# A change to a kernel

A Trainium2 kernel in Tile. Each change is traced through the code before it is run; then its result is given, and at the end why.

## The inputs

From the reference program:

~~~python
D_MODEL = 1024
BATCH = 1
SEQ = 512
DEPTH = 2
A_HEADS = 4
A_HEAD_DIM = 64
A_WIDTH = A_HEADS * 2 * A_HEAD_DIM
Q_BLOCK = 128
B_WIDTH = 512
B_GROUPS = 4
B_GROUP_DIM = B_WIDTH // B_GROUPS
B_CHUNK = 128
C_HEADS = 8
C_HEAD_DIM = 64
C_WIDTH = C_HEADS * C_HEAD_DIM
C_PATTERNS = ((128, 1), (512, 4), (2048, 16))
C_BLOCK = 128
N_BRANCH = 3
BRANCH_WIDTH = 512
IN_COLS = 4 * A_WIDTH + 3 * B_WIDTH + 4 * C_WIDTH + N_BRANCH * D_MODEL
ROPE_THETA = 500000.0
ROPE_FRAC = 4
EPS = 1e-6
kernel_name = 'hybrid_diffattn_sgu_dilated_gated_merge'
_drawn_inputs = setup_inputs
def setup_inputs(seed: int = 0) -> dict:
    key = jax.random.key(seed)
    ks = jax.random.split(key, 16)
    f32 = jnp.float32
    x = jax.random.normal(ks[0], (BATCH, SEQ, D_MODEL), f32)
    positions = jnp.broadcast_to(jnp.arange(SEQ, dtype=jnp.int32)[None, :], (BATCH, SEQ))
    norm_g = 1.0 + 0.05 * jax.random.normal(ks[1], (DEPTH, D_MODEL), f32)
    w_in = jax.random.normal(ks[2], (DEPTH, D_MODEL, IN_COLS), f32) * D_MODEL ** -0.5
    lam_q1 = 0.1 * jax.random.normal(ks[3], (DEPTH, A_HEAD_DIM), f32)
    lam_k1 = 0.1 * jax.random.normal(ks[4], (DEPTH, A_HEAD_DIM), f32)
    lam_q2 = 0.1 * jax.random.normal(ks[5], (DEPTH, A_HEAD_DIM), f32)
    lam_k2 = 0.1 * jax.random.normal(ks[6], (DEPTH, A_HEAD_DIM), f32)
    subln_g = 1.0 + 0.05 * jax.random.normal(ks[7], (DEPTH, 2 * A_HEAD_DIM), f32)
    sgu_ln_g = 1.0 + 0.05 * jax.random.normal(ks[8], (DEPTH, B_WIDTH), f32)
    sgu_ln_b = 0.02 * jax.random.normal(ks[9], (DEPTH, B_WIDTH), f32)
    sgu_w = jax.random.normal(ks[10], (DEPTH, B_GROUPS, B_CHUNK, B_CHUNK), f32) * B_CHUNK ** -0.5
    sgu_b = 1.0 + 0.1 * jax.random.normal(ks[11], (DEPTH, B_GROUPS, B_CHUNK), f32)
    w_branch = jax.random.normal(ks[12], (DEPTH, N_BRANCH, BRANCH_WIDTH, D_MODEL), f32) * BRANCH_WIDTH ** -0.5
    w_out = jax.random.normal(ks[13], (DEPTH, D_MODEL, D_MODEL), f32) * (2.0 * D_MODEL) ** -0.5
    final_g = 1.0 + 0.05 * jax.random.normal(ks[14], (D_MODEL,), f32)
    return {'x': x, 'positions': positions, 'norm_g': norm_g, 'w_in': w_in,
            'lam_q1': lam_q1, 'lam_k1': lam_k1, 'lam_q2': lam_q2, 'lam_k2': lam_k2,
            'subln_g': subln_g, 'sgu_ln_g': sgu_ln_g, 'sgu_ln_b': sgu_ln_b,
            'sgu_w': sgu_w, 'sgu_b': sgu_b, 'w_branch': w_branch, 'w_out': w_out,
            'final_g': final_g}
def setup_inputs(seed=0):
    import zlib
    import numpy as np
    out = dict(_drawn_inputs(seed))
    spreads = {}
    factors = {'lam_q1': 2.984,
     'lam_k1': 3.338,
     'lam_q2': 3.522,
     'subln_g': 4.694,
     'sgu_ln_g': 8.0,
     'sgu_ln_b': 28.677,
     'sgu_b': 2.706}
    for name, (base, spread) in spreads.items():
        noise = np.random.default_rng([zlib.crc32(name.encode()), seed]).standard_normal(out[name].shape)
        drawn = base * np.exp(spread * noise) if base else spread * noise
        out[name] = __import__('jax').numpy.asarray(drawn.astype(out[name].dtype))
    for name, factor in factors.items():
        out[name] = (out[name] * factor).astype(out[name].dtype)
    return out
~~~

## The kernel

This version passes the check below.

~~~python
import math
from functools import partial
from contextlib import ExitStack, contextmanager
import concourse.bass as bass
import concourse.tile as tile
from concourse import mybir
from concourse._compat import with_exitstack
from concourse.masks import make_identity
F32 = mybir.dt.float32
F32R = mybir.dt.float32r
BF16 = mybir.dt.bfloat16
I32 = mybir.dt.int32
AF = mybir.ActivationFunctionType
ALU = mybir.AluOpType
AX = mybir.AxisListType
PSUM = bass.MemoryType.PSUM
P = 128
D = 1024
S = 512
DEPTH = 2
KC = D // P
EPS = 1e-6
BIG = 3.0e38
GELU_C = math.sqrt(2.0 / math.pi)
C_AQ, C_AK, C_AV, C_AZ = 0, 512, 1024, 1536
C_U, C_VB, C_BZ = 2048, 2560, 3072
C_CQ, C_CK, C_CV, C_CZ = 3584, 4096, 4608, 5120
C_GL = 5632
BR_A, BR_B, BR_C = 0, 1, 2
RAWB = 2
PRIO = 300
LOMOD = 5
FIRST_G = 32
FILLS = 25
STEPS = ((0, 1), (2,), (3,))
PAIRS = (("q", 0, "k", 0), ("z", 0, "q", 1), ("k", 1, "z", 1), ("q", 2, "k", 2), ("z", 2, "q", 3), ("k", 3, "z", 3))
NEEDS = ((0,), (1, 2), (3,), (4, 5))
NEEDS_Z = (1, 2, 4, 5)
EIGHT = {("pp", br, i) for br in (BR_A, BR_C) for i in range(6) if (br, i) != (BR_C, 5)}
EIGHT |= {("bz2", 0), ("bz2", 2), ("gl2", BR_B, 0)}
def plan():
    start = [("vb",), ("val", BR_A), ("val", BR_C), ("mix",), ("pp", BR_A, 0)]
    a = [("pp", BR_A, 1), ("pp", BR_A, 2), ("u2", 0)] + [("pp", BR_A, i) for i in range(3, 6)] + [("vbn",), ("u2", 2), ("bz2", 0), ("pp", BR_C, 0)]
    c = [("pp", BR_C, i) for i in range(1, 6)] + [("bz2", 2)]
    gl = [("gl2", n, d) for d in (0, 2, 4, 6) for n in (BR_B, BR_A, BR_C)]
    pb = [("pb", n, d) for d in (0, 2, 4, 6) for n in (BR_B, BR_A, BR_C)]
    end = gl[:1] + [("after", "C"), ("sgu",)] + gl[1:2]
    for i in range(12):
        end += [pb[i], ("pb", pb[i][1], pb[i][2] + 1)] + gl[i + 2 : i + 3]
    return start + a + [("after", "A")] + c + end + [("out",)]
COLS = {BR_A: (C_AQ, C_AK, C_AV, C_AZ), BR_C: (C_CQ, C_CK, C_CV, C_CZ)}
def pair_units(it, a, b):
    return [("T", a), ("T", b)] if it in EIGHT else [("S", a, b)]
def item_units(it):
    kind = it[0]
    if kind in ("vb", "val"):
        c = C_VB if kind == "vb" else C_AV if it[1] == BR_A else C_CV
        return [("M", c, k) for k in range(4)]
    if kind in ("u2", "bz2"):
        c = C_U if kind == "u2" else C_BZ
        return pair_units(it, c + it[1] * P, c + it[1] * P + P)
    if kind == "pp":
        cols = dict(zip("qkvz", COLS[it[1]]))
        a, i, b, j = PAIRS[it[2]]
        c = cols[a] + i * P, cols[b] + j * P
        return pair_units(it, *c)
    if kind == "gl2":
        c = C_GL + it[1] * D + it[2] * P
        return pair_units(it, c, c + P)
    if kind == "pb":
        return [("B", it[1], it[2] // 2)] if it[2] % 2 == 0 else []
    if kind == "out":
        return [("O", e) for e in range(8)]
    return []
GROUPS = [u for it in plan() for u in item_units(it)]
UNITS = [u for g in GROUPS for u in ([("T", g[1]), ("T", g[2])] if g[0] == "S" else [g])]
NU = len(UNITS)
NSLOT = 6
@with_exitstack
def hybrid_kernel(ctx: ExitStack, tc, xT, posr, wpack, tabs, cvec, pvec, rvec, lamv, sguw, outT):
    nc = tc.nc
    V, A, G, T = nc.vector, nc.scalar, nc.gpsimd, nc.tensor
    SE = (G, V, G, G)
    def pool(name, bufs=1, **kw):
        return ctx.enter_context(tc.tile_pool(name=name, bufs=bufs, **kw))
    const = pool("const")
    wp = pool("wp")
    per = pool("per")
    att = pool("att")
    tmp = pool("tmp")
    sm = pool("sm", bufs=4)
    dr = pool("dr", space=bass.MemoryType.DRAM)
    pj_p = pool("pj", bufs=2, space=PSUM)
    s_p = pool("s", bufs=2, space=PSUM)
    to_p = pool("to", bufs=4, space=PSUM)
    def t2k(tag, bufs=2, dt=F32, name=None):
        return tmp.tile([P, S], dt, tag=tag, bufs=bufs, name=name or tag)
    def t4k(tag, bufs, dt=F32, name=None):
        return att.tile([P, 2, S], dt, tag=tag, bufs=bufs, name=name or tag)
    def ps_pj():
        return pj_p.tile([P, S], F32, tag="pj", name="ps_pj")
    def ps_s():
        return s_p.tile([P, S], F32, tag="s", name="ps_s")
    def ps_to():
        return to_p.tile([P, S], F32, tag="to", name="ps_to")
    raws, slots = {}, []
    newest = [None, None]
    @contextmanager
    def behind_weights():
        with tc.issue_after(newest[0]), tc.issue_after(newest[1]):
            yield
    made, used, loaded, split_up = [0], [0], [0], [0]
    def load():
        while loaded[0] < min(split_up[0] + RAWB, NU * DEPTH):
            raws[loaded[0]] = raw = wp.tile([P, 1024], F32, tag="raw", bufs=RAWB, name="raw")
            nc.sync.dma_start(out=raw, in_=wpack[loaded[0]])
            loaded[0] += 1
    def load_half(u, i):
        if i == 0:
            raws[u] = wp.tile([P, 1024], F32, tag="raw", bufs=RAWB, name="raw")
            loaded[0] += 1
        nc.sync.dma_start(out=raws[u][:, i * S : i * S + S], in_=wpack[u, :, i * S : i * S + S])
    def slot(src, dst=None):
        if dst is None:
            made[0] += 1
            hi = wp.tile([P, S], F32R, tag="whi", bufs=NSLOT, name="whi")
            lo = wp.tile([P, S], F32R, tag="wlo", bufs=NSLOT - 1, name="wlo")
        else:
            hi, lo = dst
        on_g = made[0] % LOMOD == 0 and made[0] > FIRST_G
        with tc.high_priority(offset=PRIO):
            newest[0] = A.activation(out=hi, in_=src, func=AF.Copy).ins
            r = (G if on_g else V).tensor_tensor(out=lo, in0=src, in1=hi.bitcast(F32), op=ALU.subtract)
            if not on_g:
                newest[1] = r.ins
        slots.append((hi, lo))
    def weights():
        for l in range(DEPTH):
            for g in GROUPS:
                u = split_up[0]
                load()
                if g[0] == "S":
                    r1, r2 = raws.pop(u), raws.pop(u + 1)
                    a11, a12, a21, a22 = r1[:, :S], r1[:, S:], r2[:, :S], r2[:, S:]
                    t12, t34 = t4k("pr", 2, name="t12"), t4k("pr", 2, name="t34")
                    s1, s2, s3, s4 = t12[:, 0, :], t12[:, 1, :], t34[:, 0, :], t34[:, 1, :]
                    slot(a11)
                    yield
                    slot(a12)
                    yield
                    slot(a22)
                    with tc.high_priority(offset=PRIO):
                        SE[0].tensor_tensor(out=s1, in0=a21, in1=a22, op=ALU.add)
                        SE[1].tensor_tensor(out=s2, in0=s1, in1=a11, op=ALU.subtract)
                        SE[2].tensor_tensor(out=s3, in0=a11, in1=a21, op=ALU.subtract)
                        SE[3].tensor_tensor(out=s4, in0=a12, in1=s2, op=ALU.subtract)
                    split_up[0] += 2
                    load()
                    yield
                    for src in (s2, s3, s1, s4):
                        slot(src)
                        yield
                    continue
                raw = raws.pop(u)
                for i in range(2):
                    dst = None
                    if g[0] == "O" and g[1] >= KC // 2 and l == DEPTH - 1:
                        k = 2 * g[1] + i - KC
                        dst = xh[:, k, :], xl[:, k, :]
                    slot(raw[:, i * S : i * S + S], dst)
                    if i == 1:
                        split_up[0] += 1
                        load()
                    yield
    wgen = weights()
    def ahead(n=NSLOT):
        while made[0] - used[0] < n:
            if next(wgen, 0) == 0:
                return
    def take(n):
        while len(slots) < n:
            next(wgen)
        out = slots[:n]
        del slots[:n]
        return out
    def spent(n):
        used[0] += n
        ahead()
    one = const.tile([P, 1], F32, name="one")
    V.memset(one, 1.0)
    A.activation(out=one, in_=one, func=AF.Copy)
    pv = const.tile([P, 42], F32, name="pv")
    nc.scalar.dma_start(out=pv, in_=pvec)
    ng = pv[:, 0:16].rearrange("p (l k) -> p l k", l=DEPTH)
    fg = pv[:, 16:24]
    ln = pv[:, 26:42].rearrange("p (l i g) -> p l i g", l=DEPTH, i=2)
    cv = const.tile([P, 12], F32, name="cv")
    posi = const.tile([P, 32], I32, name="posi")
    tab = const.tile([P, 2, S], F32, name="tab")
    xh = per.tile([P, KC, S], F32R, name="xh")
    xl = per.tile([P, KC, S], F32R, name="xl")
    mh = per.tile([P, 4, 4, 256], F32R, name="mh")
    ml = per.tile([P, 4, 4, 256], F32R, name="ml")
    class X:
        def __init__(self, first=False):
            self.first = first
            self.h = att.tile([P, KC, S], F32R, tag="vs", name="xuh")
            self.l = []
            self.f = []
            self.ss = t2k("ob", name="ssum")
        def raw(self, kc):
            if kc % 2 == 0:
                self.f.append(t4k(("pth", "ptl")[kc // 4], 3, name="xf"))
            return self.f[kc // 2][:, kc % 2, :]
        def take(self, kc, l):
            xf = self.f[kc // 2][:, kc % 2, :]
            if kc % 2 == 0:
                self.l.append(t4k(("kh", "q")[kc // 4], 2, F32R, name="xul"))
            xl_ = self.l[kc // 2][:, kc % 2, :]
            A.activation(out=self.h[:, kc, :], in_=xf, func=AF.Copy, scale=ng[:, l, kc : kc + 1])
            V.scalar_tensor_tensor(
                out=xl_, in0=xf, scalar=ng[:, l, kc : kc + 1], in1=self.h[:, kc, :].bitcast(F32), op0=ALU.mult,
                op1=ALU.subtract,
            )
            self.square(kc)
        def square(self, kc, c=slice(0, S), part=False):
            xf = self.f[kc // 2][:, kc % 2, c]
            if kc == 0:
                A.activation(out=self.ss[:, c], in_=xf, func=AF.Square)
            else:
                sq = t2k("t1", name="sq")
                A.activation(out=sq[:, c], in_=xf, func=AF.Square)
                if part and kc == KC - 1:
                    self.sq = sq
                    return
                (V if kc == KC - 1 or self.first or c.start else G).tensor_tensor(out=self.ss[:, c], in0=self.ss[:, c], in1=sq[:, c], op=ALU.add)
        def pair(self, kc):
            return self.h[:, kc, :], self.l[kc // 2][:, kc % 2, :]
    x0 = X(True)
    for kc in range(KC):
        nc.sync.dma_start(out=x0.raw(kc), in_=xT[kc])
        if kc < 4:
            load_half(kc // 2, kc % 2)
    ident = const.tile([P, P], F32, name="ident")
    make_identity(nc, ident)
    ones = const.tile([P, P], F32, name="ones")
    V.memset(ones, 1.0)
    mhalf = const.tile([P, 4], F32, name="mhalf")
    V.memset(mhalf, -0.5)
    cosr = const.tile([P, S], F32, name="cosr")
    sinr = const.tile([P, S], F32, name="sinr")
    neglam = const.tile([P, DEPTH], F32, name="neglam")
    sg = const.tile([P, DEPTH], F32, name="sg")
    def tables():
        nc.scalar.dma_start(out=cv, in_=cvec)
        nc.scalar.dma_start(out=posi, in_=posr)
        G.memset(cosr, 1.0)
        G.memset(sinr, 0.0)
        r32 = t2k("ob", name="r32")
        hl = sm.tile([P, 2, 32], F32R, tag="r32", bufs=1, name="r32r")
        t, k = (t2k("sh", name="turn")[:, :320] for _ in range(2))
        ang, turns, kk, sn, nsn, cs, m = (r32[:, 32 * i : 32 * i + 32] for i in range(7))
        M0, M1 = 1.5 * 2.0**23, 1.5 * 2.0**35
        V.tensor_copy(out=ang, in_=posi)
        V.tensor_scalar(out=ang, in0=ang, scalar1=cv[:, 0:1], scalar2=None, op0=ALU.mult)
        V.tensor_copy(out=hl[:, 0, :], in_=ang)
        V.tensor_tensor(out=hl[:, 1, :], in0=ang, in1=hl[:, 0, :].bitcast(F32), op=ALU.subtract)
        def frac(t, k, mg):
            G.tensor_scalar(out=k, in0=t, scalar1=mg, scalar2=mg, op0=ALU.add, op1=ALU.subtract)
            G.tensor_tensor(out=t, in0=t, in1=k, op=ALU.subtract)
        G.tensor_tensor(
            out=t.rearrange("p (a j c) -> p a j c", a=2, j=5),
            in0=hl.bitcast(F32).unsqueeze(2).to_broadcast([P, 2, 5, 32]),
            in1=cv[:, 2:12].rearrange("p (a j) -> p a j", a=2).unsqueeze(3).to_broadcast([P, 2, 5, 32]), op=ALU.mult,
        )
        frac(t, k, M1)
        frac(t, k, M0)
        V.tensor_reduce(out=turns, in_=t.rearrange("p (i c) -> p c i", i=10), axis=AX.X, op=ALU.add)
        frac(turns, kk, M0)
        A.activation(out=sn, in_=turns, func=AF.Sin, scale=2.0 * math.pi)
        G.tensor_scalar(out=nsn, in0=sn, scalar1=-1.0, scalar2=None, op0=ALU.mult)
        V.scalar_tensor_tensor(out=m, in0=turns, scalar=-1.0, in1=turns, op0=ALU.mult, op1=ALU.max)
        A.activation(out=cs, in_=m, func=AF.Sin, scale=-2.0 * math.pi, bias=cv[:, 1:2])
        trig = dr.tile([3, 8, S], F32, name="trig")
        for i, t in enumerate((cs, nsn, sn)):
            nc.sync.dma_start(out=trig[i].rearrange("f (g j) -> (f g) j", j=32), in_=t)
        for b in (0, 64):
            for r in (0, 8):
                nc.sync.dma_start(out=cosr[b + r : b + r + 8, :], in_=trig[0])
                nc.sync.dma_start(out=sinr[b + r : b + r + 8, :], in_=trig[1 + r // 8])
    def lambdas():
        nc.sync.dma_start(out=tab, in_=tabs)
        lam_in = t2k("z", 5, name="lam_in")
        nc.sync.dma_start(out=lam_in, in_=lamv.partition_broadcast(P))
        l4 = lam_in.rearrange("p (l q t d) -> p l q t d", l=DEPTH, q=2, t=2)
        lp = t2k("z", 5, name="lp")
        lpv = lp[:, : DEPTH * 2 * 64].rearrange("p (l q d) -> p l q d", l=DEPTH, q=2)
        le = const.tile([P, DEPTH * 2], F32, name="le")
        lam_init = [0.8 - 0.6 * math.exp(-0.3 * l) for l in range(DEPTH)]
        for l in range(DEPTH):
            V.tensor_tensor(out=lpv[:, l], in0=l4[:, l, :, 0, :], in1=l4[:, l, :, 1, :], op=ALU.mult)
            V.tensor_reduce(out=le[:, 2 * l : 2 * l + 2], in_=lpv[:, l], axis=AX.X, op=ALU.add)
        A.activation(out=le, in_=le, func=AF.Exp)
        for l in range(DEPTH):
            nl = neglam[:, l : l + 1]
            V.tensor_tensor(out=nl, in0=le[:, 2 * l + 1 : 2 * l + 2], in1=le[:, 2 * l : 2 * l + 1], op=ALU.subtract)
            V.tensor_scalar(out=nl, in0=nl, scalar1=-lam_init[l], scalar2=None, op0=ALU.add)
            V.tensor_scalar(
                out=sg[:, l : l + 1], in0=pv[:, 24 + l : 25 + l], scalar1=0.5 * (1.0 - lam_init[l]), scalar2=None,
                op0=ALU.mult,
            )
    tables()
    for kc in range(KC):
        x0.take(kc, 0)
        if kc % 2 == 1:
            ahead(min(NSLOT, kc + 1))
    ahead()
    def rms_sum(sqs):
        n = sqs[0].shape[-1] // P
        ps = ps_s()
        for b in range(n):
            for i, sq in enumerate(sqs):
                T.matmul(
                    ps[:, b : b + 1], lhsT=sq[:, b * P : (b + 1) * P], rhs=ones[:, 0:1], start=i == 0,
                    stop=i == len(sqs) - 1,
                )
        ro = sm.tile([P, 4], F32, tag="ro", name="ro")[:, :n]
        V.tensor_scalar(out=ro, in0=ps[:, :n], scalar1=1.0 / D, scalar2=EPS, op0=ALU.mult, op1=ALU.add)
        rp = sm.tile([P, 4], F32, tag="rp", bufs=2, name="rp")[:, :n]
        G.tensor_tensor(out=rp, in0=ro, in1=mhalf[:, :n], op=ALU.pow)
        return rp
    def rms_spread(rp):
        n = rp.shape[-1]
        dg = t2k("ob", name="dg")[:, : n * P]
        V.tensor_tensor(
            out=dg.rearrange("p (b j) -> p b j", b=n), in0=ident.unsqueeze(1).to_broadcast([P, n, P]),
            in1=rp.unsqueeze(2).to_broadcast([P, n, P]), op=ALU.mult,
        )
        bc = ps_s()[:, : n * P]
        T.matmul(bc, lhsT=ones, rhs=dg, start=True, stop=True)
        return bc
    def mm3(ps, wh, wl, mh, ml, first, last):
        T.matmul(ps, lhsT=wh, rhs=mh, start=first, stop=False)
        T.matmul(ps, lhsT=wh, rhs=ml, start=False, stop=False)
        T.matmul(ps, lhsT=wl, rhs=mh, start=False, stop=last)
    def split(dst_h, dst_l, src, e=V):
        A.activation(out=dst_h, in_=src, func=AF.Copy)
        e.tensor_tensor(out=dst_l, in0=src, in1=dst_h.bitcast(F32), op=ALU.subtract)
    def proj_T(ps, src):
        for i, (wh, wl) in enumerate(take(2)):
            wh, wl = (w.rearrange("p (k c) -> p k c", k=4) for w in (wh, wl))
            for k in range(4):
                kc = 4 * i + k
                mm3(ps, wh[:, k, :], wl[:, k, :], *src(kc), kc == 0, kc == KC - 1)
                if k == 3:
                    spent(1)
                yield 0.65
    def proj_M(banks, src, at):
        for k2 in range(4):
            for i, (wh, wl) in enumerate(take(2)):
                kc = 2 * k2 + i
                mh_, ml_ = src(kc)
                for tb in range(4):
                    ts = slice(tb * P, (tb + 1) * P)
                    T.matmul(banks[tb], lhsT=mh_[:, ts], rhs=wh, start=kc == 0, stop=False)
                    T.matmul(banks[tb], lhsT=ml_[:, ts], rhs=wh, start=False, stop=False)
                    T.matmul(banks[tb], lhsT=mh_[:, ts], rhs=wl, start=False, stop=kc == KC - 1)
                    if tb == 3:
                        spent(1)
                    yield 0.65
                if kc in at:
                    at[kc]()
    def xs(kc):
        return xh[:, kc, :], xl[:, kc, :]
    swap = list(range(8, 16)) + list(range(0, 8)) + list(range(16, 32))
    def rope(z, out):
        sh = t2k("ob", name="rsh")
        V.stream_shuffle(out=sh, in_=z, mask=swap)
        V.tensor_tensor(out=out, in0=z, in1=cosr, op=ALU.mult)
        G.tensor_tensor(out=sh, in0=sh, in1=sinr, op=ALU.mult)
        G.tensor_tensor(out=out, in0=out, in1=sh, op=ALU.add)
        return out
    def silu2(ps, z=None):
        if z is None:
            z = t2k("z", 5)
        th = t2k("z", 5, name="th")
        A.activation(out=th, in_=ps, func=AF.Tanh, scale=0.5)
        V.scalar_tensor_tensor(out=z, in0=th, scalar=1.0, in1=ps, op0=ALU.add, op1=ALU.mult)
        return z
    def gelu2(z, out):
        n = z.shape[-1]
        w = t2k("t1", name="gw")[:, :n]
        th = t2k("z", 5, name="gth")[:, :n]
        A.activation(out=w, in_=z, func=AF.Square)
        V.scalar_tensor_tensor(out=w, in0=w, scalar=1.0 / 0.044715, in1=z, op0=ALU.add, op1=ALU.mult)
        A.activation(out=th, in_=w, func=AF.Tanh, scale=0.044715 * GELU_C)
        V.scalar_tensor_tensor(out=out, in0=th, scalar=1.0, in1=z, op0=ALU.add, op1=ALU.mult)
    HALF = (slice(0, 64), slice(64, 128))
    LT, RT = slice(0, 256), slice(256, 512)
    def mixes(blocks):
        for h in range(2):
            b11, b12, b21, b22 = blocks(h)
            def t2(tag, bufs=2):
                return t2k(tag, bufs, name="tm").rearrange("p (k c) -> p k c", k=2)
            m1, m2, m3, m4 = t2("t1"), t2("ob"), t2("sh"), t2("z", 5)
            V.tensor_tensor(out=m1, in0=b12, in1=b11, op=ALU.subtract)
            G.tensor_tensor(out=m3, in0=b22, in1=b12, op=ALU.subtract)
            V.tensor_tensor(out=m2, in0=b22, in1=m1, op=ALU.subtract)
            G.tensor_tensor(out=m4, in0=b21, in1=m2, op=ALU.subtract)
            for i, m in enumerate((m1, m2, m3, m4)):
                split(mh[:, i, 2 * h : 2 * h + 2, :], ml[:, i, 2 * h : 2 * h + 2, :], m)
    def seven(bank=ps_to):
        def prod(src):
            ((wh, wl),) = take(1)
            wh, wl = (w.rearrange("p (k c) -> p k c", k=4) for w in (wh, wl))
            ps = bank()[:, :256]
            for k in range(4):
                mm3(ps, wh[:, k, :], wl[:, k, :], *src(k), k == 0, k == 3)
                if k == 3:
                    spent(1)
                yield 0.325
            return ps
        def quarter(i, c):
            return lambda k: (xh[:, 4 * i + k, c], xl[:, 4 * i + k, c])
        def mixed(i):
            return lambda k: (mh[:, i, k, :], ml[:, i, k, :])
        z1, z2 = (t2k("z", 5, name="zs") for _ in range(2))
        ea, eb = t2k("sh", name="ea"), t2k("t1", name="eb")
        e1, e2, e3, e4 = ea[:, LT], ea[:, RT], eb[:, LT], eb[:, RT]
        def add(out, ps, o, e=V):
            e.tensor_tensor(out=out, in0=ps, in1=o, op=ALU.add)
        p = yield from prod(quarter(0, LT))
        A.activation(out=e1, in_=p, func=AF.Copy)
        p = yield from prod(quarter(1, LT))
        add(z1[:, LT], p, e1)
        p = yield from prod(mixed(3))
        A.activation(out=z2[:, LT], in_=p, func=AF.Copy)
        p = yield from prod(mixed(1))
        add(e2, p, e1)
        p = yield from prod(mixed(2))
        add(e3, p, e2)
        add(z2[:, LT], z2[:, LT], e3, G)
        p = yield from prod(mixed(0))
        add(e4, p, e2)
        add(z2[:, RT], p, e3)
        p = yield from prod(quarter(1, RT))
        add(z1[:, RT], p, e4)
        return z1, z2
    def layer(l, xu, parts):
        last = l == DEPTH - 1
        done = set()
        qk = {}
        val = {}
        mg = []
        yhl = {}
        ny = {}
        sgu, norm = {}, {}
        def new_y(name="yf"):
            return att.tile([P, 4, S], F32, tag="yf", bufs=3, name=name)
        def i_vb():
            sgu["vb"] = vb = new_y("vb")
            sgu["uz"] = [t4k(t, 3, name="uz") for t in ("pth", "ptl")]
            st = sm.tile([P, 4, 6], F32, tag="st", bufs=1, name="st")
            def norm_sum():
                norm["rst"] = rms_sum([xu.ss])
            def spread():
                bc = rms_spread(norm["rst"])
                norm["rbc"] = rbc = t2k("sh", name="rbc")
                A.activation(out=rbc, in_=bc, func=AF.Copy)
            banks = [ps_to() for _ in range(4)]
            yield from proj_M(banks, xu.pair, {1: norm_sum, 4: spread})
            mv = sm.tile([P, 4, 2], F32, tag="mv", bufs=1, name="mv")
            rv = sm.tile([P, 4, 1], F32, tag="rv", bufs=1, name="rv")
            sgu["norm"] = st, mv, rv
            for tb in range(4):
                A.activation(out=vb[:, tb, :], in_=banks[tb], func=AF.Copy, scale=norm["rst"][:, tb : tb + 1])
        def prepare(kc):
            xsc = xu.f[kc // 2][:, kc % 2, :]
            st, mv, rv = sgu["norm"]
            tb = kc // 2
            o = sgu["vb"][:, tb, :]
            with behind_weights():
                V.scalar_tensor_tensor(
                    out=xsc, in0=xsc, scalar=ng[:, l, kc : kc + 1], in1=norm["rbc"], op0=ALU.mult, op1=ALU.mult
                )
                if kc % 2:
                    gelu2(o, o)
                    V.bn_stats(out=st[:, tb, :], in_=o)
                    V.bn_aggr(out=mv[:, tb, :], in_=st[:, tb : tb + 1, :])
                if kc == KC - 1:
                    V.tensor_scalar(out=rv, in0=mv[:, :, 1:2], scalar1=4.0 * EPS, scalar2=None, op0=ALU.add)
                    G.tensor_tensor(out=rv[:, :, 0], in0=rv[:, :, 0], in1=mhalf, op=ALU.pow)
        def split_x(kc):
            with behind_weights():
                split(xh[:, kc, :], xl[:, kc, :], xu.f[kc // 2][:, kc % 2, :])
                if l == 0 and kc == KC - 1:
                    lambdas()
        def i_mix():
            def blocks(h):
                a, b = xu.f[h], xu.f[2 + h]
                return a[:, :, LT], a[:, :, RT], b[:, :, LT], b[:, :, RT]
            with behind_weights():
                mixes(blocks)
            return
            yield
        def pair(it, use, bank=ps_pj):
            if it not in EIGHT:
                z = yield from seven(bank)
            for i in range(2):
                if it in EIGHT:
                    ps = ps_pj()
                    yield from proj_T(ps, xs)
                    use(i, ps, False)
                else:
                    use(i, z[i], True)
        def i_after(name):
            while name not in done:
                yield 1e6
        def i_u2(g):
            yield from pair(("u2", g), lambda i, z, own: gelu2(z, sgu["uz"][g // 2][:, i, :]))
        def i_vbn():
            vb = sgu["vb"]
            _, mv, rv = sgu["norm"]
            nb = sm.tile([P, 4], F32, tag="nb", bufs=1, name="nb")
            V.scalar_tensor_tensor(out=nb, in0=mv[:, :, 0], scalar=-1.0, in1=rv[:, :, 0], op0=ALU.mult, op1=ALU.mult)
            for tb in range(4):
                A.activation(
                    out=vb[:, tb, :], in_=vb[:, tb, :], func=AF.Identity, scale=rv[:, tb, :], bias=nb[:, tb : tb + 1]
                )
            return
            yield
        def i_bz2(g):
            def use(i, z, own):
                uz = sgu["uz"][g // 2][:, i, :]
                G.tensor_tensor(out=uz, in0=uz, in1=silu2(z, z if own else None), op=ALU.mult)
            yield from pair(("bz2", g), use)
        def i_sgu():
            vb, uz = sgu["vb"], sgu["uz"]
            sgw = [att.tile([P, S], F32, tag="kl", bufs=2, name="sgw") for _ in range(2)]
            nc.scalar.dma_start(out=sgw[0], in_=rvec[l : l + 1, :].partition_broadcast(P))
            nc.scalar.dma_start(out=sgw[1], in_=sguw[l])
            t = att.tile([P, 2, 4, S], F32R, tag="vs", name="yB")
            yhl[BR_B] = [[t[:, 0, 0:2], t[:, 0, 2:4]], [t[:, 1, 0:2], t[:, 1, 2:4]]]
            wc = sgw[1].rearrange("p (g t) -> p g t", g=4)
            G.affine_select(
                out=wc, in_=wc, pattern=[[0, 4], [1, P]], base=0, channel_multiplier=-1, compare_op=ALU.is_ge,
                fill=0.0,
            )
            pw = ps_s()
            T.matmul(pw, lhsT=ones, rhs=sgw[1], start=True, stop=True)
            add = t2k("t1", name="add")
            for g in range(4):
                gs = slice(g * P, (g + 1) * P)
                V.scalar_tensor_tensor(
                    out=add[:, gs], in0=pw[:, gs], scalar=ln[:, l, 1, g : g + 1], in1=sgw[0][:, gs], op0=ALU.mult,
                    op1=ALU.add,
                )
            yield 0.9
            for g in range(4):
                pm = ps_s()
                for tb in range(4):
                    T.matmul(
                        pm[:, tb * P : (tb + 1) * P], lhsT=vb[:, tb, g * P : (g + 1) * P],
                        rhs=wc[:, g, :], start=True, stop=True,
                    )
                ob = t2k("ob")
                V.scalar_tensor_tensor(
                    out=ob.rearrange("p (n t) -> p n t", n=4), in0=pm.rearrange("p (n t) -> p n t", n=4),
                    scalar=ln[:, l, 0, g : g + 1],
                    in1=add[:, g * P : (g + 1) * P].unsqueeze(1).to_broadcast([P, 4, P]), op0=ALU.mult, op1=ALU.add,
                )
                V.scalar_tensor_tensor(
                    out=ob, in0=ob, scalar=0.25, in1=uz[g // 2][:, g % 2, :], op0=ALU.mult, op1=ALU.mult
                )
                split(yhl[BR_B][0][g // 2][:, g % 2, :], yhl[BR_B][1][g // 2][:, g % 2, :], ob)
                yield 0.9
        def i_val(br):
            if br == BR_A:
                val[br] = v = new_y("va")
                banks = [ps_pj(), ps_pj(), ps_s(), ps_s()]
                yield from proj_M(banks, xu.pair, {kc: partial(prepare, kc) for kc in range(KC)})
                for tb in range(4):
                    A.activation(
                        out=v[:, tb, :], in_=banks[tb], func=AF.Copy, scale=norm["rst"][:, tb : tb + 1]
                    )
                return
            banks = [ps_to() for _ in range(4)]
            yield from proj_M(banks, xu.pair, {kc: partial(split_x, kc) for kc in range(KC)})
            val[br] = v = att.tile([P, 4, 8, P], F32R, tag="vs", name="vs")
            for tb in range(4):
                p8 = banks[tb].rearrange("p (h e) -> p h e", h=8)
                r, o = norm["rst"][:, tb : tb + 1], v[:, tb]
                A.activation(out=o[:, :, 0:64], in_=p8, func=AF.Copy, scale=r)
                V.scalar_tensor_tensor(
                    out=o[:, :, 64:128], in0=p8, scalar=r, in1=o[:, :, 0:64].bitcast(F32), op0=ALU.mult,
                    op1=ALU.subtract,
                )
        def i_pp(br, i):
            def use(n, ps, own):
                kind, h = PAIRS[i][2 * n : 2 * n + 2]
                if kind == "z":
                    qk[br, h, "z"] = silu2(ps, ps if own else None)
                    return
                t1 = rope(ps, ps if own else t2k("z", 5, name="t1"))
                hl = qk[br, h, kind] = t4k("q" if kind == "q" else "kh", 2, F32R, name=kind)
                split(hl[:, 0, :], hl[:, 1, :], t1)
            yield from pair(("pp", br, i), use, ps_to if (br, i) == (BR_A, 0) else ps_pj)
        gth, acc = {}, {}
        def i_gl2(n, d):
            def use(i, z, own):
                th = z if own else t2k("z", 5, name="gth")
                A.activation(out=th, in_=z, func=AF.Tanh, scale=0.5)
                gth[n, d + i] = th
            yield from pair(("gl2", n, d), use, ps_pj if (n, d) in ((BR_B, 0), (BR_A, 0)) else ps_to)
        def take_y(n):
            tags = ("kh", "q") if n == BR_A else ("pth", "ptl")
            hl = [[t4k(t, 2 if n == BR_A else 3, F32R, name="y") for _ in range(2)] for t in tags]
            yhl[n] = hl
            for h in range(4):
                split(hl[0][h // 2][:, h % 2, :], hl[1][h // 2][:, h % 2, :], ny[n][:, h, :])
        wbs = {}
        def i_pb(n, d):
            if d == 0 and n != BR_B:
                take_y(n)
            if d % 2 == 0:
                wbs[0] = take(2)
            wh, wl = (w.rearrange("p (k c) -> p k c", k=4) for w in wbs[0][d % 2])
            pb = ps_pj()
            yh, yl = yhl[n]
            for kc in range(4):
                k = kc // 2, kc % 2
                mm3(pb, wh[:, kc, :], wl[:, kc, :], yh[k[0]][:, k[1], :], yl[k[0]][:, k[1], :], kc == 0, kc == 3)
                if kc == 3:
                    spent(1)
                yield 0.65
            th = gth.pop((n, d))
            if n == BR_B:
                acc[d] = t2k("ob", name="acc")
                V.scalar_tensor_tensor(out=acc[d], in0=th, scalar=1.0, in1=pb, op0=ALU.add, op1=ALU.mult)
                return
            V.scalar_tensor_tensor(out=th, in0=th, scalar=1.0, in1=pb, op0=ALU.add, op1=ALU.mult)
            G.tensor_tensor(out=acc[d], in0=acc[d], in1=th, op=ALU.add)
            if n == BR_C:
                if d % 2 == 0:
                    if d < 6:
                        t = att.tile([P, 2, 2, S], F32R, tag="yf", bufs=3, name="mg")
                        mg.append((t[:, 0], t[:, 1]))
                    else:
                        mg.append((t4k("pth", 3, F32R, name="mgh"), t4k("ptl", 3, F32R, name="mgl")))
                split(mg[-1][0][:, d % 2, :], mg[-1][1][:, d % 2, :], acc.pop(d))
        xn = [None]
        def merged(kc):
            return mg[kc // 2][0][:, kc % 2, :], mg[kc // 2][1][:, kc % 2, :]
        def i_out():
            xn[0] = x_ = X()
            held = {}
            todo = [(e, slice(0, S)) for e in range(KC // 2 if last else KC)]
            if last:
                todo += [(e, c) for c in (LT, RT) for e in range(KC // 2, KC)]
            for e, c in todo:
                xr = t2k("sh", name="xr")[:, c]
                nc.scalar.dma_start(out=xr, in_=(xT[e, :, c] if l == 0 else x1d[e, :, c]))
                ps = ps_to()[:, c]
                if not last or e < KC // 2:
                    yield from proj_T(ps, merged)
                else:
                    if c is LT:
                        held[e] = take(2)
                    for i, (wh, wl) in enumerate(held[e]):
                        wh, wl = (w.rearrange("p (k c) -> p k c", k=4) for w in (wh, wl))
                        for k in range(4):
                            kc = 4 * i + k
                            mh, ml = merged(kc)
                            mm3(ps, wh[:, k, :], wl[:, k, :], mh[:, c], ml[:, c], kc == 0, kc == KC - 1)
                            yield 0.325
                xf = (x_.raw(e) if c.start == 0 else x_.f[e // 2][:, e % 2, :])[:, c]
                V.scalar_tensor_tensor(out=xf, in0=ps, scalar=0.5, in1=xr, op0=ALU.mult, op1=ALU.add)
                if last:
                    x_.square(e, c, True)
                else:
                    x_.take(e, l + 1)
                    nc.sync.dma_start(out=x1d[e], in_=xf)
                if c is RT and e == KC // 2:
                    final(LT)
            if last:
                final(RT)
        def final(c):
            x_ = xn[0]
            bc = rms_spread(rms_sum([x_.ss[:, c], x_.sq[:, c]]))
            for e in range(KC):
                xf = x_.f[e // 2][:, e % 2, c]
                V.scalar_tensor_tensor(out=xf, in0=xf, scalar=fg[:, e : e + 1], in1=bc, op0=ALU.mult, op1=ALU.mult)
                (nc.sync, nc.scalar)[e % 2].dma_start(out=outT[e, :, c], in_=xf)
        fns = {
            "vb": i_vb, "mix": i_mix, "vbn": i_vbn, "after": i_after, "u2": i_u2, "bz2": i_bz2, "sgu": i_sgu, "val": i_val, "pp": i_pp, "gl2": i_gl2, "pb": i_pb, "out": i_out,
        }
        def dense(items):
            for it in items:
                yield from fns[it[0]](*it[1:])
                done.add(it)
        late, ons = [], []
        def scores(br, h, step, r0=None):
            q, k = qk[br, h, "q"], qk[br, h, "k"]
            pss = [ps_s() for _ in range(2)]
            at, w0 = {}, 0
            for i in step:
                at[i] = slice(w0, w0 + (i + 1) * P)
                w0 = at[i].stop
            for i in step:
                qs = slice(i * P, (i + 1) * P)
                W = (i + 1) * P
                for t, (a, b) in enumerate(((0, 0), (0, 1), (1, 0))):
                    for m in range(2):
                        T.matmul(
                            pss[m][:, at[i]], lhsT=q[HALF[m], a, qs], rhs=k[HALF[m], b, :W], start=t == 0, stop=t == 2
                        )
            pr = t4k("pr", 2)
            rds = {}
            for i in step:
                W = (i + 1) * P
                nm = sm.tile([P, 2], F32, tag="nm", name="nm")
                den = sm.tile([P, 2], F32, tag="den", name="den")
                for m in range(2):
                    o = pr[:, m, at[i]]
                    V.tensor_tensor_reduce(
                        out=o, in0=pss[m][:, at[i]], in1=tab[:, 0 if br == BR_A else 1, S - W :], op0=ALU.add,
                        op1=ALU.min, scale=-0.125, scalar=BIG, accum_out=nm[:, m : m + 1],
                    )
                    A.activation(
                        out=o, in_=o, func=AF.Exp, scale=-1.0, bias=nm[:, m : m + 1], accum_out=den[:, m : m + 1],
                    )
                rds[i] = rd = sm.tile([P, 2], F32, tag="rd", name="rd") if r0 is None else r0[:, i, :]
                V.reciprocal(out=rd, in_=den)
                if br == BR_A:
                    c = sm.tile([P, 1], F32, tag="c", name="c")
                    V.tensor_scalar(
                        out=c, in0=den[:, 0:1], scalar1=rd[:, 1:2], scalar2=neglam[:, l : l + 1], op0=ALU.mult,
                        op1=ALU.mult,
                    )
                    V.scalar_tensor_tensor(
                        out=pr[:, 0, at[i]], in0=pr[:, 1, at[i]], scalar=c, in1=pr[:, 0, at[i]], op0=ALU.mult,
                        op1=ALU.add,
                    )
                else:
                    for m in range(2):
                        o = pr[:, m, at[i]]
                        A.activation(out=o, in_=o, func=AF.Copy, scale=rd[:, m : m + 1])
            return {i: (pr[:, :, at[i]], rds[i]) for i in step}
        def transposed(pr, m, i):
            pt = ps_to().rearrange("p (j q) -> p j q", j=4)
            for j in range(i + 1):
                T.transpose(pt[:, j, :], pr[:, m, j * P : (j + 1) * P], ident)
            return pt[:, : i + 1, :]
        def attention_a(fill):
            v = val[BR_A]
            yf = new_y()
            ny[BR_A] = yf
            prev = None
            for n in range(13):
                cur = None
                if n < 12:
                    h, step = n // 3, STEPS[n % 3]
                    need(*(("pp", BR_A, i_) for i_ in NEEDS[h]))
                    if n % 3 == 0:
                        po = ps_to().rearrange("p (i e) -> p i e", i=4)
                        r0 = sm.tile([P, 4, 2], F32, tag="r0", bufs=2, name="r0")
                        so = sm.tile([P, 4], F32, tag="so", bufs=2, name="so")
                    cur = (h, scores(BR_A, h, step, r0), po, r0, so)
                    fill()
                if prev is not None:
                    h, prs, po_, r0_, so_ = prev
                    pTs = {}
                    for i, (pr, rd) in prs.items():
                        pt = transposed(pr, 0, i)
                        pTs[i] = pT = att.tile([P, 4, P], F32, tag="pth", bufs=3, name="pT")
                        A.activation(out=pT[:, : i + 1, :], in_=pt, func=AF.Copy)
                    if late and 0 not in prs:
                        late.pop(0)()
                    fill()
                    for i, pT in pTs.items():
                        for j in range(i + 1):
                            T.matmul(
                                po_[:, i, :], lhsT=pT[:, j, :], rhs=v[:, j, h * P : (h + 1) * P], start=j == 0,
                                stop=j == i,
                            )
                        junk = tmp.tile([P, P], BF16, tag="junk", bufs=1, name="junk")
                        A.activation(
                            out=junk, in_=po_[:, i, :], func=AF.Square, scale=r0_[:, i, 0:1],
                            accum_out=so_[:, i : i + 1],
                        )
                    if 3 in prs:
                        G.tensor_scalar(out=so_, in0=so_, scalar1=1.0 / P, scalar2=EPS, op0=ALU.mult, op1=ALU.add)
                        G.tensor_tensor(out=so_, in0=so_, in1=mhalf, op=ALU.pow)
                        G.tensor_tensor(out=so_, in0=so_, in1=r0_[:, :, 0], op=ALU.mult)
                        def scaled(po_=po_, r0_=so_):
                            on = t2k("ob", name="on").rearrange("p (i e) -> p i e", i=4)
                            V.tensor_tensor(
                                out=on, in0=po_, in1=r0_.unsqueeze(2).to_broadcast([P, 4, P]), op=ALU.mult
                            )
                            return on
                        def finish(h=h):
                            on = ons.pop()
                            need(("pp", BR_A, NEEDS_Z[h]))
                            pt = ps_to()
                            for b in range(4):
                                T.transpose(pt[:, b * P : (b + 1) * P], on[:, b, :], ident)
                            V.scalar_tensor_tensor(
                                out=yf[:, h, :], in0=pt, scalar=sg[:, l : l + 1], in1=qk[BR_A, h, "z"], op0=ALU.mult,
                                op1=ALU.mult,
                            )
                        late.extend((lambda: ons.append(scaled()), finish))
                prev = cur
            fill()
        def attention_c(fill):
            yf = new_y()
            ny[BR_C] = yf
            prev = None
            for n in range(13):
                cur = None
                if n < 12:
                    h, step = n // 3, STEPS[n % 3]
                    need(*(("pp", BR_C, i_) for i_ in NEEDS[h]))
                    if n % 3 == 0:
                        po = [ps_to() for _ in range(2)]
                    if n % 3 < 2:
                        pts = []
                        for m in range(2):
                            ph = att.tile([P, 4, 256], F32R, tag="pth", bufs=3, name="pth")
                            pl = att.tile([P, 4, 256], F32R, tag="ptl", bufs=3, name="ptl")
                            for t in (ph, pl):
                                G.memset(t[:, step[0] + 1, 0:P].bitcast(F32), 0.0)
                            pts.append((ph, pl))
                    cur = (h, scores(BR_C, h, step), po, pts)
                    fill()
                if late:
                    late.pop(0)()
                if prev is not None:
                    h, prs, po_, pts_ = prev
                    for m in range(2):
                        for i, (pr, _) in prs.items():
                            pt = transposed(pr, m, i)
                            o = slice((i % 2) * P, (i % 2 + 1) * P)
                            split(pts_[m][0][:, : i + 1, o], pts_[m][1][:, : i + 1, o], pt)
                        fill(0.5)
                    i = max(prs)
                    if i % 2:
                        need(("val", BR_C))
                        v = val[BR_C]
                        c = slice((i - 1) * P, (i + 1) * P)
                        for m in range(2):
                            for j in range(i + 1):
                                for s_, pt in enumerate(pts_[m]):
                                    T.matmul(
                                        po_[m][:, c], lhsT=v[:, j, 2 * h + m, :], rhs=pt[:, j, :],
                                        start=j + s_ == 0, stop=j == i and s_ == 1,
                                    )
                    if i == 3:
                        need(("pp", BR_C, NEEDS_Z[h]))
                        ob = t2k("ob")
                        for m in range(2):
                            A.activation(out=ob[HALF[m]], in_=po_[m][64:128], func=AF.Copy)
                            V.tensor_tensor(out=ob[HALF[m]], in0=po_[m][0:64], in1=ob[HALF[m]], op=ALU.add)
                        V.scalar_tensor_tensor(
                            out=yf[:, h, :], in0=ob, scalar=0.5, in1=qk[BR_C, h, "z"], op0=ALU.mult, op1=ALU.mult
                        )
                prev = cur
        stream = dense(parts)
        debt = [0.0]
        def pull():
            return next(stream, None)
        def need(*its):
            for it in its:
                while it not in done:
                    debt[0] -= pull()
        def run(fn, budget, name):
            debt[0] = 0.0
            def fill(w=1.0):
                debt[0] += budget / FILLS * w
                while debt[0] > 0:
                    debt[0] -= pull()
            fn(fill)
            done.add(name)
        def cost(first, after):
            flat = {"vbn": 0.0}
            items = parts[parts.index(first) + 1 : parts.index(after)]
            return sum(flat.get(it[0], 10.4 if it in EIGHT else 9.1) for it in items)
        need(("pp", BR_A, 0))
        run(attention_a, cost(("pp", BR_A, 0), ("after", "A")), "A")
        run(attention_c, cost(("after", "A"), ("after", "C")), "C")
        while pull() is not None:
            pass
        return xn[0]
    x1d = dr.tile([KC, P, S], F32, name="x1d")
    x = x0
    for l in range(DEPTH):
        x = layer(l, x, plan())
def _tables():
    import numpy as np
    q = np.arange(P)[:, None] + (S - P)
    k = np.arange(S)[None, :]
    delta = q - k
    causal = np.where(delta >= 0, 0.0, -BIG)
    count = (delta <= 128).astype(int) + (delta % 4 == 0) + (delta % 16 == 0)
    count = np.where(delta >= 0, count, 0)
    logc = np.where(count > 0, 8.0 * np.log(np.maximum(count, 1)), -BIG)
    tabs = np.stack([causal, logc], axis=1).astype(np.float32)
    cvec = np.zeros((P, 12), np.float32)
    rest = 0.15915494309189533576888376337251436203445964574
    for j in range(5):
        e = math.floor(math.log2(abs(rest)))
        q = math.floor(rest * 2.0 ** (11 - e)) * 2.0 ** (e - 11)
        cvec[:, 2 + j] = cvec[:, 7 + j] = q
        rest -= q
    cvec[:, 0] = np.repeat(500000.0 ** (-np.arange(8) * 2.0 / 16.0), 16).astype(np.float32)
    cvec[:, 1] = np.float32(math.pi / 2.0)
    return np.ascontiguousarray(tabs), cvec
def _pack(i):
    import numpy as np
    i = {k: np.asarray(v) for k, v in i.items()}
    w = np.empty((DEPTH * NU, P, 1024), np.float32)
    for l in range(DEPTH):
        wi = i["w_in"][l].reshape(KC, P, -1)
        wb = i["w_branch"][l].reshape(3, 4, P, 4, 2, P)
        wo = i["w_out"][l].reshape(KC, P, KC, P)
        for n, u in enumerate(UNITS):
            if u[0] == "T":
                a = wi[:, :, u[1] : u[1] + P].transpose(1, 0, 2)
            elif u[0] == "M":
                a = wi[2 * u[2] : 2 * u[2] + 2, :, u[1] : u[1] + 512].transpose(1, 0, 2)
            elif u[0] == "B":
                a = wb[u[1], :, :, u[2]].transpose(1, 2, 0, 3)
            else:
                a = wo[:, :, u[1]].transpose(1, 0, 2)
            w[l * NU + n] = a.reshape(P, 1024)
    tabs, cvec = _tables()
    pvec = np.concatenate(
        [
            i["norm_g"].reshape(DEPTH * KC, P).T,
            i["final_g"].reshape(KC, P).T,
            i["subln_g"].T,
            np.stack([i["sgu_ln_g"], i["sgu_ln_b"]], axis=1).reshape(DEPTH * 2 * 4, P).T,
        ],
        axis=1,
    )
    rvec = i["sgu_b"].reshape(DEPTH, S)
    lamv = np.stack([i["lam_q1"], i["lam_k1"], i["lam_q2"], i["lam_k2"]], axis=1).reshape(1, -1)
    sguw = i["sgu_w"].transpose(0, 3, 1, 2).reshape(DEPTH, P, S)
    c = np.ascontiguousarray
    return {
        "in_xT": c(i["x"].reshape(S, D).T).reshape(KC, P, S),
        "in_posr": c(np.tile(i["positions"].reshape(16, 32), (8, 1))),
        "in_wpack": w,
        "in_tabs": tabs,
        "in_cvec": cvec,
        "in_pvec": c(pvec),
        "in_rvec": c(rvec),
        "in_lamv": c(lamv),
        "in_sguw": c(sguw),
    }
def kernel(**inputs):
    import numpy as _np
    import concourse.bacc as _bacc
    import concourse.tile as _tile
    from concourse.bass_utils import run_bass_kernel_spmd as _run
    nc = _bacc.Bacc("TRN2", target_bir_lowering=False, num_devices=1, dynamic_dma_scratch_size=1024)
    arrays = _pack(inputs)
    args = [
        nc.dram_tensor(name, a.shape, mybir.dt.from_np(a.dtype), kind="ExternalInput").ap()
        for name, a in arrays.items()
    ]
    args.append(nc.dram_tensor("out_0", (KC, P, S), F32, kind="ExternalOutput").ap())
    with _tile.TileContext(nc, schedule_with_timeline_sim=True) as tc:
        hybrid_kernel(tc, *args)
    r = _run(nc, [arrays], core_ids=[0])
    got = _np.asarray(r.results[0]["out_0"]).reshape(D, S)
    return _np.ascontiguousarray(got.T).reshape(1, S, D)
~~~

## The check

Each version is built for the chip and then run in the instruction-level simulator with its race detector on. The run must end, and the outputs must be finite and agree with the reference within bounds. A version can fail by a data race, a semaphore race, a deadlock, NaN or inf, wrong values, a read of memory that it has not written, or a refusal by the build. The simulator fills memory that was never written with NaN and refuses most reads of bytes that still belong to an earlier tile. Tile gives a tile its slot at its first write; tiles of one tag take their slots in the order in which the code first writes them, while other ready work may be reordered; a deadlock over slots is found when the kernel is built.

## Change 1, to the kernel above

~~~diff
--- before.py
+++ after.py
@@ -14,6 +14,7 @@
 ALU = mybir.AluOpType
 AX = mybir.AxisListType
 PSUM = bass.MemoryType.PSUM
+ORDER = mybir.DependencyInfo(mybir.DependencyClass.NoSync, mybir.DependencyReason.DATA)
 P = 128
 D = 1024
 S = 512
@@ -76,6 +77,16 @@
 UNITS = [u for g in GROUPS for u in ([("T", g[1]), ("T", g[2])] if g[0] == "S" else [g])]
 NU = len(UNITS)
 NSLOT = 6
+class Behind:
+    def __init__(self, tc, eng, newest, n):
+        self.tc, self.eng, self.newest, self.n = tc, eng, newest, n
+    def __getattr__(self, name):
+        fn = getattr(self.eng, name)
+        def issue(*a, **k):
+            r = fn(*a, **k)
+            self.tc.add_manual_dep(r.ins, self.newest[self.n].name, ORDER, reason="behind the weights")
+            return r
+        return issue
 @with_exitstack
 def hybrid_kernel(ctx: ExitStack, tc, xT, posr, wpack, tabs, cvec, pvec, rvec, lamv, sguw, outT):
     nc = tc.nc
@@ -120,7 +131,7 @@
             raws[u] = wp.tile([P, 1024], F32, tag="raw", bufs=RAWB, name="raw")
             loaded[0] += 1
         nc.sync.dma_start(out=raws[u][:, i * S : i * S + S], in_=wpack[u, :, i * S : i * S + S])
-    def slot(src, dst=None):
+    def slot(src, dst=None, plain=True):
         if dst is None:
             made[0] += 1
             hi = wp.tile([P, S], F32R, tag="whi", bufs=NSLOT, name="whi")
@@ -129,10 +140,12 @@
             hi, lo = dst
         on_g = made[0] % LOMOD == 0 and made[0] > FIRST_G
         with tc.high_priority(offset=PRIO):
-            newest[0] = A.activation(out=hi, in_=src, func=AF.Copy).ins
-            r = (G if on_g else V).tensor_tensor(out=lo, in0=src, in1=hi.bitcast(F32), op=ALU.subtract)
-            if not on_g:
-                newest[1] = r.ins
+            a = nc.scalar.activation(out=hi, in_=src, func=AF.Copy).ins
+            r = (G if on_g else nc.vector).tensor_tensor(out=lo, in0=src, in1=hi.bitcast(F32), op=ALU.subtract)
+            if plain and dst is None:
+                newest[0] = a
+                if not on_g:
+                    newest[1] = r.ins
         slots.append((hi, lo))
     def weights():
         for l in range(DEPTH):
@@ -158,7 +171,7 @@
                     load()
                     yield
                     for src in (s2, s3, s1, s4):
-                        slot(src)
+                        slot(src, plain=False)
                         yield
                     continue
                 raw = raws.pop(u)
@@ -890,6 +903,7 @@
         while pull() is not None:
             pass
         return xn[0]
+    V, A = Behind(tc, nc.vector, newest, 1), Behind(tc, nc.scalar, newest, 0)
     x1d = dr.tile([KC, P, S], F32, name="x1d")
     x = x0
     for l in range(DEPTH):
~~~

### Trace

1. The hunks, in order.
 - `ORDER`: a NoSync dependency object. It touches no buffer.
 - `Behind`: wraps an engine. Every call also runs `add_manual_dep(r.ins, newest[n].name, ORDER)`.
 - `slot`: gains `plain=True`, issues on `nc.scalar`/`nc.vector`, and updates `newest` only if `plain and dst is None`. Tags `whi` and `wlo` keep 6 and 5 slots.
 - `weights`: the four mixed Strassen operands are issued with `plain=False`.
 - Before the layer loop, `V, A = Behind(...)` with indices 1 and 0.

2. Which code sees the wrapped engines? `V` and `A` are locals of `hybrid_kernel`, and closures look them up when called. Code run before the rebinding (`tables`, the `x0.take` loop, the first `ahead`) used the plain engines. `SE = (G, V, G, G)` and the default `e=V` of `split` were evaluated early, so they keep plain `nc.vector`. `lambdas`, `rms_sum`, `rope`, `silu2`, `gelu2`, `seven` (with its `add`), `scores`, `i_out` and `X.take` from layer 0 onward get `Behind`. `newest[0]` and `newest[1]` were set by the earlier `ahead` calls: slots 1 to 6 come from the `vb` units, all plain, and `made > FIRST_G` is false. So no `None` is dereferenced.

3. Is the edge's direction the intended one? `issue_after(ins)` puts the edge to `ins` from each instruction that its block traces on `ins`'s engine. `add_manual_dep(r.ins, newest.name, ...)` likewise goes from the wrapped instruction to the weight instruction, and both are on one engine. So a wrapped VectorE instruction cannot be issued until the subtraction in `newest[1]` has been, and a wrapped ScalarE instruction until the copy in `newest[0]` has been. An order-only edge creates no race by itself. It can close a cycle if the weight instruction waits for something that the wrapped one must deliver.

4. What does the weight instruction wait for? `ahead` fills until `made - used` is 6. With U slots spent, the newest is slot U+6.
 - `whi` has 6 slots, so hi of U+6 needs hi of U, whose matmuls are already traced.
 - `wlo` has `NSLOT - 1` = 5 slots, so lo of U+6 finds lo of U+1 to U+5 live. It needs the matmuls of slot U+1, which are traced after the current point.

 Every wrapped VectorE instruction therefore waits for the next weight product when `newest[1]` is slot U+6. The question is whether that product ever needs the waiting instruction.

5. Consecutive products inside `seven` with `ps_pj`, 2 banks. The evacuation of product n may wait for matmul n+1. Matmul n+1 needs the bank of product n-1, whose evacuation waited at most for matmul n. Two banks keep this chain moving. With `proj_T`, two slots per bank, the same holds with more room.

6. `take_y`, which feeds the very next `pb` product. Its `split` uses the wrapped `A` and the plain `V`. The wrapped copy waits only on `newest[0]`, a hi, which by step 4 waits on traced matmuls. The raw tile for that hi needs the splits two raws earlier, hence lo slots well before U+1 or at most already freed ones. No cycle there.

7. `i_val(BR_C)` evacuates its `to` banks with `A.activation` and `V.scalar_tensor_tensor`, after which come `mix`, which has no products, and `pp A 0`. That is in `EIGHT`, so it uses `ps_pj`, and the pj banks were released by ScalarE in `i_val(BR_A)`. Its operands `xh`, `xl` come from `split_x`, whose last part is needed by kc=7 only, in the second slot. The first slot can run, so this closes.

8. The boundary between layers. In layer 0 `i_out` runs e = 0..7, each with `ps = ps_to()[:, c]`, then `proj_T`, then `V.scalar_tensor_tensor(out=xf, in0=ps, ...)`, the only reader of that bank. After e = 7 all layer 0 slots are spent. Next is layer 1's `i_vb`: `banks = [ps_to() for _ in range(4)]`, and each kc's product writes `banks[0]` to `banks[3]`. The `to` pool has 4 banks, last held by e = 4, 5, 6, 7. So `banks[3]` needs the bank of e = 7 to be released.

9. Which slot is `newest[1]` at that evacuation? Slots of layer 0:
 - `vb`, `val` A, `val` C: 3 × 8 = 24.
 - `pp` A: 6 × 4 = 24. `pp` C 0 to 4: 20. `pp` C 5: 7.
 - `u2`: 2 × 7 = 14. `bz2`: 2 × 4 = 8.
 - `gl2`: 4 + 11 × 7 = 81. `pb`: 12 × 2 = 24. `out`: 8 × 2 = 16.

 The total is 218, and `made` counted all of them, since `dst` is set only in the last layer. The last `spent(1)` of e = 7 sets used to 218, and `ahead` raises made to 224 before `proj_T` yields. Slots 219 to 224 are `vb` slots of layer 1: plain, `dst` None. 224 % 5 is 4, so slot 224 is not on GpSimd and `newest[1]` is its subtraction on VectorE.

10. Following the chain at e = 7:
 - the evacuation of bank e = 7 is behind lo 224;
 - lo 224 needs one of lo 219 to 223 freed;
 - each of those is read by a `T.matmul(banks[tb], ..., rhs=wl, ...)` for all four tb, the last on `banks[3]`;
 - `banks[3]` gets its bank only when e = 7's bank is released, which is by that evacuation.

 Could another slot free first? Slot 218's lo is already counted as released; 219 to 223 all write `banks[3]`. Could another bank serve? Tiles of tag `to` are first written in code order, so the four `vb` banks follow e = 7 and take all four. The cycle has no other exit. Before the change the evacuation had no edge to lo 224, so VectorE could drain the bank first.

11. Remaining places. `plain=False` keeps the mixed operands, which wait for `pr` slots, out of `newest`; it does not help here because the `vb` slots are plain. In the last layer `O` slots with `dst` are excluded, and no further layer follows. Operands and memory sizes are unchanged, so no new legality or space question arises.

12. Weighing: no race or stale read was found. The one fault is the closed wait of step 10 between layer 0's output and layer 1's `vb`, fixed by slot counts and present on every schedule. The forecast is a deadlock over slots, found when the kernel is built.

Verdict before the run: it deadlocks (chance of passing: 7 in 100).

### Result

The version deadlocked.

~~~text
DeadlockException: Deadlock detected!
Tile raw_6120 (needed by I-6121, InstDMACopy from kernel.py::127) is waiting for a slot of tag 'raw' (without tag= or offset=, a tile's tag is its name) of pool 'wp' (bufs=2); all of that tag's slots are held by raw_6030, raw_6074.
Tile wlo_6117 (needed by I-6119, InstTensorTensor from kernel.py::144) is waiting for a slot of tag 'wlo' (without tag= or offset=, a tile's tag is its name) of pool 'wp' (bufs=5); all of that tag's slots are held by wlo_6011, wlo_6027, wlo_6055, wlo_6071, wlo_6101.
Tile whi_6149 (needed by I-6151, InstActivation from kernel.py::143) is waiting for a slot of tag 'whi' (without tag= or offset=, a tile's tag is its name) of pool 'wp' (bufs=6); all of that tag's slots are held by whi_6010, whi_6026, whi_6054, whi_6070, whi_6100, whi_6116.
Tile ps_to_6136 (needed by I-6146, InstMatmult from kernel.py::378) is waiting for a slot of tag 'to' of pool 'to' (bufs=4); all of that tag's slots are held by ps_to_6087, ps_to_6133, ps_to_6134, ps_to_6135.
If the tiles on a line above must be live at the same time, raise bufs= for their tag or give some of them another tag.
  line 986, in kernel: with _tile.TileContext(nc, schedule_with_timeline_sim=True) as tc:
~~~

## Trying a fix

Step 10 found it: ps_to_6136 is banks[3], ps_to_6087 the bank of e = 7, wlo_6117 the lo of slot 224; the five held wlo tiles are slots 219 to 223. The bank's drain must be issued without the edge to newest[1].

~~~diff
--- before.py
+++ after.py
@@ -688,5 +688,5 @@
                             yield 0.325
                 xf = (x_.raw(e) if c.start == 0 else x_.f[e // 2][:, e % 2, :])[:, c]
-                V.scalar_tensor_tensor(out=xf, in0=ps, scalar=0.5, in1=xr, op0=ALU.mult, op1=ALU.add)
+                nc.vector.scalar_tensor_tensor(out=xf, in0=ps, scalar=0.5, in1=xr, op0=ALU.mult, op1=ALU.add)
                 if last:
                     x_.square(e, c, True)
~~~

With plain nc.vector the drain of e = 7 waits only for its matmuls and xr, so banks[3] gets its bank, slot 219 is consumed and lo 224 follows. The rest of X.take stays behind lo 224, which needs only the product of kc=0. No tile or count changes. Layer 1 counts slots from 218, so GpSimd takes other subtractions and some VectorE edges are tighter than in layer 0; a hidden second wait there is the remaining risk. Chance of passing: 79 in 100.

The patched version passed the check.

The run confirms that dropping the edge on this one drain lets both layers build and pass; the patched version was not run on a chip. That cures the fault, at the price of the intended order for this drain at every e and in both layers, though only e = 7 of layer 0 closed the wait. "The rest of X.take stays behind lo 224" holds for its VectorE work; the ScalarE work is behind hi 224.

## Why change 1 failed

The deciding rule comes from the code: `ahead` keeps six products prepared, while `wlo` can hold five unspent. An order edge to the sixth lo is therefore also a wait for the next product, and it must not sit on the drain that this product's bank needs. Before the change the same five slots stood, but `V` was plain and `i_out` lies outside `behind_weights`, so the bank could drain first.

On a chip. The build stops while the instructions are being ordered, so no program exists and nothing reaches a chip.

The trace in hindsight. Step 10 decided it, and steps 4, 8 and 9, on which it rests, hold. Recounted, layer 0 has 24 + 24 + 20 + 7 + 14 + 8 + 81 + 24 + 16 = 218 slots, so `made` is 224 and 224 % 5 = 4 keeps the subtraction on VectorE.

No step rested on left-out lines. That the waits looked at in steps 5 to 7 close is borne out for both layers: the patched version keeps the five lo slots and the edges there, and it passed. The runs showed no second fault.

To carry over. When a change orders evacuations behind the newest prefetched tile, count whether that tile can get its slot while every earlier prefetched one is unspent. Test this wherever the next consumers need what the evacuation delivers, be it its data or the very PSUM bank that it frees, as at a boundary between layers.
